# A change to a kernel

A Trainium2 kernel in raw Bass. Each change is traced through the code before it is run; then its result is given, and at the end why.

## The inputs

From the reference program:

~~~python
D_MODEL = 2048
BATCH = 1
SEQ = 256
DEPTH = 1
CHUNK = 64
Q_BLOCK = 128
ROPE_THETA = 10000.0
EPS = 1e-6
MIX_WIDTH = D_MODEL
HEAD_DIM = 128
A_WIDTH = MIX_WIDTH // 2
B_WIDTH = MIX_WIDTH - A_WIDTH
A_HEADS = A_WIDTH // HEAD_DIM
B_HEADS = B_WIDTH // HEAD_DIM
IDX_HEADS = 16
IDX_DIM = 64
TOPK_MAX = 256
SPLITS = (A_WIDTH, A_WIDTH, A_WIDTH, A_WIDTH, IDX_HEADS * IDX_DIM, IDX_DIM, IDX_HEADS,
          B_WIDTH, B_WIDTH, B_WIDTH, B_WIDTH)
N_IN = sum(SPLITS)
GRID_W = 64
N_Q_HEADS = 8
N_KV_HEADS = 2
Q_PER_KV = N_Q_HEADS // N_KV_HEADS
ATTN_W = N_Q_HEADS * HEAD_DIM
KV_W = N_KV_HEADS * HEAD_DIM
HYENA_W = D_MODEL - ATTN_W
HYENA_GROUPS = 8
HYENA_ORDER = 2
SHORT_TAPS = 3
FILTER_EMB = 33
FILTER_HIDDEN = 64
DECAY_TARGET = 1e-2
FAST_DECAY_PCT = 0.3
SLOW_DECAY_PCT = 1.5
IN_W = (HYENA_ORDER + 1) * HYENA_W + ATTN_W + 2 * KV_W + 2 * D_MODEL
D_FF = -(-8 * D_MODEL // (3 * 256)) * 256
_drawn_inputs = setup_inputs
def setup_inputs(seed=0):
    out = dict(first_inputs(seed))
    for name, value in second_inputs(seed + 1).items():
        if name != "x":
            out[name + "_2"] = value
    return out
def setup_inputs(seed=0):
    import zlib
    import numpy as np
    out = dict(_drawn_inputs(seed))
    spreads = {}
    factors = {'ada_b': 3.035,
     'norm_g': 7.099,
     'q_norm_g': 8.0,
     'k_norm_g': 8.0,
     'idx_k_norm_g': 8.0,
     'hgrn_lb_logits': 8.0,
     'hgrn_norm_g': 26.101,
     'b_gate_2': 64.0,
     'hy_conv_b_2': 51.432,
     'flt_b1_2': 64.0,
     'flt_b2_2': 64.0,
     'flt_b3_2': 64.0,
     'flt_freq_2': 64.0,
     'q_norm_g_2': 46.018,
     'k_norm_g_2': 37.933,
     'mix_norm_g_2': 3.631,
     'flt_w1_2': 8.0,
     'flt_w2_2': 8.0,
     'flt_w3_2': 8.0,
     'flt_w4_2': 8.0,
     'ffn_norm_g_2': 8.0}
    for name, (base, spread) in spreads.items():
        noise = np.random.default_rng([zlib.crc32(name.encode()), seed]).standard_normal(out[name].shape)
        drawn = base * np.exp(spread * noise) if base else spread * noise
        out[name] = jnp.asarray(drawn.astype(out[name].dtype))
    for name, factor in factors.items():
        out[name] = (out[name] * factor).astype(out[name].dtype)
    return out
~~~

## The kernel

This version passes the check below. Parts that the changes do not touch are left out, as marked.

~~~python
import itertools
import math
from contextlib import ExitStack
import numpy as np
import concourse.bass as bass
from concourse import mybir
from concourse.alu_op_type import AluOpType as ALU
F32 = mybir.dt.float32
F32R = mybir.dt.float32r
I32 = mybir.dt.int32
ACT = mybir.ActivationFunctionType
AX = mybir.AxisListType
P = 128
SEQ = 256
TT = SEQ // P
D = 2048
KT = D // P
# ... lines 18 to 20 left out
A_W = 1024
# ... lines 22 to 27 left out
R_Q = I_W + IDX_H
R_F, R_I, R_G = R_Q + A_W, R_Q + 2 * A_W, R_Q + 3 * A_W
N_IN = R_G + A_W
# ... lines 31 to 38 left out
EMB, HID = 33, 64
FK = 3
# ... lines 41 to 44 left out
PARTS = CK // HT
HRING = 4
FT_MAIN = 32
NEG = -1.0e30
ADA_GATE = 4
ADA_RING = 6
H1_TURNED = (13, 14, 15)
SPREAD_AT = 12
ADA_AT = (2, 0, 1, 1, 1, 1, 1, 1)
FIRST_CHUNKS_AT = (15, 17, 19, 21)
N_ADA = 3 * D // GW
REPLACED = -3.4e38
MASKED = -3.0e38
PI_1, PI_2, PI_3 = 3.140625, 9.67502593994140625e-4, 1.509957990978376432e-7
ROUND = 12582912.0
SIN_C = (-1.6666666666666666e-1, 8.333333333333333e-3, -1.984126984126984e-4, 2.755731922398589e-6,
         -2.505210838544172e-8, 1.6059043836821613e-10)
ROWS_A = (("norm_g", KT), ("mix_norm_g_2", KT), ("ffn_norm_g_2", KT), ("hy_conv_w_2", 72))
ROWS_B = (("hy_conv_b_2", 24), ("hy_bias_2", 8), ("ada_b", 2 * KT), ("hgrn_norm_g", 1), ("hgrn_lb_logits", 2 * A_W // P))
C_NORM, C_MIX, C_FFN, C_CW, C_CB, C_HB, C_AB, C_HG, C_LB = 0, KT, 2 * KT, 3 * KT, P, P + 24, P + 32, P + 32 + 2 * KT, P + 33 + 2 * KT
IQ_W = (GW + IDX_D + IDX_H) // 2
GROUPS_IN = ([(R_F + GW * q, GW) for q in range(2)] + [(R_Q + GW * q, GW) for q in range(2)]
             + [(R_I + GW * q, GW) for q in range(2)] + [(I_Q + GW + IQ_W, IQ_W), (I_Q + GW, IQ_W), (I_Q, GW)]
             + [(A_Q + GW * q, GW) for q in range(8)]
             + [(R_G + GW * q, GW) for q in range(2)])
IN_F, IN_RQ, IN_RI, IN_S, IN_IQ, IN_Q, IN_K, IN_V, IN_AG, IN_RG = 0, 2, 4, 6, 7, 9, 11, 13, 15, 17
F_AT = 19
D_AT = (25, 29, 33, 40)
TURN_AT = (36, 47)
HEAD_AT = 50
OUT_AT = HEAD_AT + 2 * NH + 5
GATE_AT = [20 + 7 * i // 2 for i in range(4 * ADA_GATE)]
GATE_SUM_AT = 82
INDEX_AT = (86, 90, 104)
QK_AT = 117
K_SCALED_AT = (118, 124)
K_LATE_AT = 121
K_LATE_STEP = 3
AT_AT = 124
MIX_AT = 146
LEAD = 3
STREAMS = ("v", "x1", "x0")
GROUPS_I2 = ([(HY * p + GW * q, GW) for p in (2, 1, 0) for q in range(2)] + [(B_Q + GW * q, GW) for q in range(3)]
# ... lines 88 to 103 stand in the diff
Y_AT = 132
YA_AT = 133
class Gemm:
    chunks = 0
    groups_before = 0
    def __init__(self, sources, k_tiles, groups, columns=None, halved=False):
        self.halved = halved
        self.sources, self.cpg, self.groups, self.columns = sources, k_tiles // CK, groups, columns
        self.parts = PARTS * self.cpg
        self.c0, self.g0 = Gemm.chunks, Gemm.groups_before
        self.n0 = PARTS * self.c0
        Gemm.chunks += self.cpg * groups
        Gemm.groups_before += groups
    def source(self, j):
        v, c0 = self.sources[j % len(self.sources)]
        return v, self.columns[j][0] if self.columns else c0 + GW * (j // len(self.sources))
    def width(self, j):
        return self.columns[j][1] if self.columns else GW
    def part(self, j, n=0):
        if self.halved and j < 2:
            half, rest = divmod(n, self.parts // 2)
            return self.n0 + self.parts * half + self.parts // 2 * j + rest
        return self.n0 + self.parts * j + n
    def last(self, j):
        return self.part(j, self.parts - 1)
    def end(self):
        return self.part(self.groups)
class Spare:
    def __init__(self, work):
        self.work, self.left, self.since, self.over = work, 0.0, 0, False
    def step(self, part, share=1e9):
        self.left = min(self.left + share, max(share, 1.2))
        while not self.over and self.left > 0 and self.since <= part:
            x = next(self.work, None)
            if x is None:
                self.over = True
            elif isinstance(x, int):
                self.since = x
            else:
                self.left -= x
    def rest(self):
        for _ in self.work:
            pass
        self.over = True
def build(nc, a, out):
    Gemm.chunks = Gemm.groups_before = 0
    ctx = ExitStack()
    with ctx:
# ... lines 152 to 156 left out
        qaT = sb("qaT", [P, NH, SEQ], F32, st)
# ... lines 158 to 163 left out
        x_res = sb("x_res", [P, TT, D])
# ... lines 165 to 219 left out
        sb("weights_below", [P, HRING * HT * GW], F32, st)
        sc_pT1 = sb("sc_pT1", [P, 4, TT, P], F32, st)
        st.close()
        st = ExitStack()
        sb("attention_below", [P, HRING * HT * GW], F32, st)
        sc_s = sb("sc_s", [P, 4, SEQ], F32, st)
        sc_p = sb("sc_p", [P, 4, SEQ], F32, st)
        sc_pT = sb("sc_pT", [P, 4, TT, P], F32, st)
        st.close()
        st = ExitStack()
        sb("taps_below", [P, HRING * HT * GW], F32, st)
        hf = sb("hf", [P, TT, HY], F32, st)
        hb = sb("hb", [P, TT, HY], F32, st)
        st.close()
        ring_end = ctx.enter_context(nc.sbuf_tensor("ring_room", [P, 2 * HRING * HT * GW], F32))
        st = ExitStack()
        h_hi = sb("h_hi", [P, KT, SEQ], F32R, st)
        h_lo = sb("h_lo", [P, KT, SEQ], F32R, st)
        st.close()
        st = ExitStack()
        sb("mod_rows_below", [P, KT - 4, SEQ], F32, st)
        mod_rows = sb("mod_rows", [P, 2, GW], F32, st)
        st.close()
        h_room = ctx.enter_context(nc.sbuf_tensor("h_room", [P, 2 * KT * SEQ], F32))
        st = ExitStack()
        raw = sb("raw", [P, RING, CK, GW], F32, st)
        st.close()
        raw_lo = sb("raw_lo", [P, RING, CK, GW], F32R)
        st = ExitStack()
        sb("hbuf_below", [P, TT, D], F32, st)
        rows_a = sb("rows_a", [P, P], F32, st)
        rows_b = sb("rows_b", [P, P], F32, st)
        w1_rows = sb("w1_rows", [EMB, P], F32, st)
        st.close()
        st = ExitStack()
        proj = sb("proj", [P, TT, N_IN], F32, st)
        trig = sb("trig", [P, 2, TT, 96], F32, st)
        gains = sb("gains", [P, 4, HD], F32, st)
        st.close()
        gate_raw = [proj[:, c, A_Q:A_Q + CK * GW].rearrange("p (k n) -> p k n", k=CK) for c in range(2)]
        lb, lb_cols = proj[:, :, I_Q:I_Q + A_W], cols[:, C_LB:C_LB + 2 * A_W // P].rearrange("p (q c) -> p q c", q=2)
        ada_raw = [proj[:, t, c:c + 2 * A_W] for t, c in ((0, R_Q), (0, R_I), (1, R_Q), (1, R_I), (1, A_Q), (1, A_V))]
        kc = proj[:, :, R_F:R_F + A_W]
        lf = ka = proj[:, :, A_G:A_G + A_W]
        qa = proj[:, :, R_G:R_G + A_W]
        decays = [proj[:, q // 2, A_V + (q % 2) * GW:A_V + (q % 2) * GW + GW] for q in range(4)]
        sq_junk = proj[:, 1, R_I + 2 * HD:R_I + 3 * HD]
# ... lines 267 to 272 stand in the diff
        sc_s1 = sc_r
        sc_p1 = proj[:, 1, I_Q:I_Q + A_W].rearrange("p (a n) -> p a n", a=4)
        sel_add = sc_i
        sn_filter = xtmp[:].rearrange("p a n -> p (a n)")[:, 0:5 * P].rearrange("p (a n) -> p a n", a=5)
        st = ExitStack()
        proj_r = sb("proj_r", [P, TT, N_IN], F32R, st)
        st.close()
        lf_hi = proj_r[:, :, I_Q:I_Q + A_W]
        st = ExitStack()
        hbuf = sb("hbuf", [P, TT, D], F32, st)
        st.close()
        st = ExitStack()
        proj2 = sb("proj2", [P, TT, N_IN2], F32, st)
        ax = sb("ax", [P, 2, TT, HD // 2], F32, st)
        gains2 = sb("gains2", [P, 2, HD], F32, st)
        dft = sb("dft", [P, 2, TT, SEQ], F32, st)
        turns2 = sb("turns2", [P, 2, HD], F32, st)
        sq_junk2 = sb("sq_junk2", [P, HD], F32, st)
        st.close()
        st = ExitStack()
        hid_hi = sb("hid_hi", [P, FT_MAIN, SEQ], F32R, st)
        hid_lo = sb("hid_lo", [P, FT_MAIN, SEQ], F32R, st)
        act_t = sb("act_t", [P, 3, TT, GW], F32, st)
        st.close()
        gate_bias_slot = [gate[:, 2 * GW + q * GW:2 * GW + q * GW + GW] for q in range(2)]
        decay = proj2[:, :, B_G:B_G + HY]
        kc_f, ks_f = (proj2[:, :, B_G + (2 + q) * HY:B_G + (3 + q) * HY] for q in range(2))
        z_tok = proj2[:, :, 0:HY]
        x0T = [proj2[:, c // 4, HY + (c % 4) * SEQ:HY + (c % 4) * SEQ + SEQ] for c in range(8)]
        q2T, k2T, v2 = (proj2[:, :, c:] for c in (B_Q, B_K, B_V))
        w4 = gate
        dft_t = gate[:, 0:2 * TT * SEQ].rearrange("p (a t n) -> p a t n", a=2, t=TT)
        merged = proj2[:, :, 0:D]
        y_t = [proj2[:, c // 4, D + (c % 4) * SEQ:D + (c % 4) * SEQ + SEQ] for c in range(8)]
        ps = [ctx.enter_context(nc.psum_tensor(f"ps{i}", [P, TT, GW], F32)) for i in range(2)]
        pm = [ctx.enter_context(nc.psum_tensor(f"pm{i}", [P, GW], F32)) for i in range(4)]
        mod_sums, mod_turns = (ps[1][:, 1], pm[3]), (ps[1][:, 0], pm[3])
        w1v = a["w_in"].rearrange("a (c k p) n -> (a c) p k n", k=CK, p=P)
        w2v = a["w_in_2"].rearrange("a (c k p) n -> (a c) p k n", k=CK, p=P)
        def view(name):
            return a[name].rearrange("a (c k p) n -> (a c) p k n", k=CK, p=P)
        g_in = Gemm([(w1v, 0)], KT, len(GROUPS_IN), GROUPS_IN, halved=True)
        g_o = Gemm([(view("w_out"), 0)], KT, 4)
        g_i2 = Gemm([(w2v, 0)], KT, len(GROUPS_I2), GROUPS_I2)
# ... lines 317 to 346 left out
        def stream(sp, gm, beside=None):
            for j in range(2 if gm.halved else 0, gm.groups):
                for c in range(gm.cpg):
                    load(sp, gm, j, c)
                if beside is not None:
                    beside(j)
        def load(sp, gm, j, c):
            k = gm.part(j, PARTS * c) // PARTS
            if k >= RING:
                sp.wait_ge(mm_done, PARTS * (k + 1 - RING))
            v, o = gm.source(j)
            sp.dma_start(raw[:, k % RING, :, 0:gm.width(j)], v[c][:, :, o:o + gm.width(j)]).then_inc(landed[k % RING], 16)
# ... lines 359 to 375 left out
        def multiply_group(pe, gm, j, stat, before=None, beside=None, rows=False, ns=None):
# ... lines 377 to 416 left out
        def multiply(pe, gm, stat, before=None, beside=None):
            for j in range(gm.groups):
                multiply_group(pe, gm, j, stat, before if j == 0 else None, beside)
        filled = sem("filled")
# ... lines 421 to 427 left out
        def bank(pe, key, reader):
            u = len(order)
            if u == EARLY_UNITS + 1:
                pe.wait_ge(sig("mod_ready"), 2)
# ... lines 432 to 447 left out
        def sig(name):
            if name not in signals:
                signals[name] = sem(name)
            return signals[name]
# ... lines 452 to 465 left out
        def mix_rows_of(u):
            return proj[:, :, (A_Q if u < 4 else R_Q) + 2 * HD * (u % 4):][:, :, 0:2 * HD]
        AT_STEPS = [(t, NH // 2 * half + h) for half in range(2) for t in range(TT) for h in range(NH // 2)]
# ... lines 469 to 476 left out
        def _(pe):
# ... lines 478 to 492 left out
            def turn_vectors():
                pe.wait_ge(sig("rows_in"), 16 * 12)
                pe.wait_ge(sig("rows_clear"), 3)
                for key, t_, n in (("ra", rows_a, P), ("rb", rows_b, P)):
                    nc.tensor.transpose(bank(pe, key, "v")[:, 0:n], t_[:], ident[:]).then_inc(filled, 1)
                nc.tensor.transpose(bank(pe, "w1", "v")[:, 0:EMB], w1_rows[:], ident[0:EMB, 0:EMB]).then_inc(filled, 1)
            pe.wait_ge(sig("c_silu"), 1)
            pe.wait_ge(sig("sums_clear"), 2)
            def sum_rows(i):
                half, k = divmod(i, KT)
                pe.wait_ge(ada_landed[i % ADA_RING], 16 * (i // ADA_RING + 1))
                for q in range(CK):
                    m = mm(mod_sums[half][CHUNK // 2 * q:CHUNK // 2 * q + 1, :], c_sig[:, k:k + 1],
                           ada_raw[i % ADA_RING][:, q * GW:q * GW + GW], start=(k == 0), stop=(k == KT - 1), skip_group_check=True)
                m.then_inc(ada_used, 1)
            def turn_sums(half):
                pe.wait_ge(sig("mod_read"), half + 1)
                for q in range(CK):
                    m = nc.tensor.transpose(mod_turns[half][:, q * P:q * P + P], mod_rows[:, half, q * P:q * P + P], ident[:])
                m.then_inc(sig("mod_turned"), 1)
            for i in range(KT):
# ... lines 514 to 521 left out
                if i in H1_TURNED:
                    pe.wait_ge(sig("h1_rows"), 1)
# ... lines 524 to 565 left out
            def turn_scaled(n):
                for x, (name, src) in enumerate((("qa", qa), ("ka", ka), ("qb", proj[:, :, R_Q:R_Q + A_W]))):
# ... lines 568 to 571 left out
            def inside(h):
                pe.wait_ge(sig("decays"), 16)
                evacuated(pe, g_in, IN_RI + h // 4)
                for q in range(2):
                    b = bank(pe, ("ds", h, q), "v")
                    part = slice(CHUNK * q, CHUNK * q + CHUNK)
                    for t in range(TT - q):
                        m = mm(b[:, t * HD:t * HD + HD], kc[part, t, h * HD:h * HD + HD],
                               proj[part, t, R_I + h * HD:R_I + h * HD + HD])
# ... lines 581 to 589 left out
            def recur(h):
# ... lines 591 to 593 left out
                for t in range(TT):
                    mm(b[:, t * HD:t * HD + HD], at_buf[:, TT * (h % 2) + t], proj[:, t, R_I + h * HD:R_I + h * HD + HD])
# ... lines 596 to 601 left out
            def index():
                for u in range(IDX_H // 4):
                    yield INDEX_AT[0] + u // 2
                    pe.wait_ge(sig("qi_roped"), 1)
                    turn_heads_unit("qi", proj[:, :, I_Q:I_Q + A_W], u, "a")
# ... lines 607 to 630 left out
            def attend_beside():
                for x, (name, c0) in enumerate((("q", A_Q), ("k", A_K))):
                    for u in range(NH // 2 if x == 0 else NH // 4):
                        yield QK_AT + 3 * x + u // 2
                        pe.wait_ge(sig("qk_roped"), x + 1)
                        turn_heads_unit(name, proj[:, :, c0:c0 + A_W], u, "a")
                drained(("k", NH // 4 - 1))
                n = len(AT_STEPS)
                for i in range(n + 6):
                    yield AT_AT + i
                    if 0 <= i - K_LATE_STEP < NH // 4:
                        pe.wait_ge(sig("qk_roped"), 3)
                        turn_heads_unit("k", proj[:, :, A_K:A_K + A_W], NH // 4 + i - K_LATE_STEP, "a")
# ... lines 644 to 655 left out
                    if 0 <= i - 6 < n:
# ... lines 657 to 659 left out
                        for c in range(t + 1):
                            m = mm(b[:, 0:HD], sc_pT1[:, (i - 6) % 4, c], proj[:, c, A_V + h * HD:A_V + h * HD + HD],
# ... lines 662 to 671 left out
            def block_one():
# ... lines 673 to 678 left out
                yield from rows_turned("h2", x_res, H2_PARTS, lambda u: pe.wait_ge(sig("h2_added"), u // 2 + 1))
# ... lines 680 to 694 left out
            for j in range(2):
                for n in range(g_in.parts // 2):
                    for i in itertools.islice(left, ADA_AT[g_in.part(j, n)]):
                        sum_rows(i)
                    if j == 1 and n == 0:
                        pe.wait_ge(sig("mod_ready"), 1)
# ... lines 701 to 715 left out
            def filter_spectrum():
                for n in range(2):
                    yield i2(LAYER_AT[n])
                    pe.wait_ge(sig(f"sin{n + 1}"), 1)
                    mm(bank(pe, ("layer", n), "v")[:, 0:P], w23[:, n], h3T[:]).then_inc(filled, 1)
                for n in range(4):
                    yield i2(TAPS_AT + n)
# ... lines 723 to 726 left out
                    for odd, t in ((1, 0), (0, 1), (0, 0), (1, 1)):
                        part = slice(HID * t, HID * t + HID)
# ... lines 729 to 732 left out
                yield i2(NORM_AT)
# ... lines 734 to 738 left out
                for i in range(8):
                    yield i2(SPEC_AT + i)
# ... lines 741 to 746 left out
            def hyena():
# ... lines 748 to 760 left out
                for i in range(8):
                    yield i2(ZSPEC_AT + i + 2 * (i // 4))
# ... lines 763 to 766 left out
                for c in range(8):
                    yield i2(CONV_AT + c)
# ... lines 769 to 820 left out
            def block_two():
                yield from rows_turned("mg", merged, MG_PARTS, lambda u: pe.wait_ge(sig("merged_rows"), u // 2 + 1))
                yield from rows_turned("h3", x_res, H3_PARTS, lambda u: evacuated(pe, g_o2, u // 2))
# ... lines 824 to 856 left out
        def _(dve):
# ... lines 858 to 868 left out
            def sine(sn, dst, arg, w, cos_w, last):
                n_, m_, r_, r2, q_ = (sn[:, q, 0:w] for q in range(5))
# ... lines 871 to 885 left out
                link(v.tensor_scalar(q_, r2, SIN_C[5], None, ALU.mult))
                yield 1.0
                for c in SIN_C[4::-1]:
                    link(v.scalar_tensor_tensor(q_, q_, c, r2, ALU.add, ALU.mult))
                    yield 0.5
                link(v.tensor_tensor(q_, q_, r_, ALU.mult))
                link(v.tensor_tensor(q_, q_, r_, ALU.add))
# ... lines 893 to 901 left out
                last(v.tensor_tensor(dst, q_, m_, ALU.mult))
# ... lines 903 to 947 left out
            def normalise(name):
# ... lines 949 to 953 left out
                for t in range(TT):
                    link(v.tensor_scalar(hbuf[:, t], x_res[:, t], hs[:, 0, t:t + 1], None, ALU.mult))
# ... lines 956 to 1001 left out
            for t_ in (rows_a, rows_b):
                v.memset(t_[:], 0.0).then_inc(sig("rows_clear"), 1)
# ... lines 1004 to 1012 left out
            v.tensor_copy(w1T[:, 0, 0:EMB], content(dve, "w1", "v")[:, 0:EMB]).then_inc(used["v"], 1)
            drained("w1")
            w_, wh_, wl_ = (w1T[:, q, 0:EMB] for q in range(3))
# ... lines 1016 to 1044 left out
            ki = proj[:, :, I_K:I_K + IDX_D].rearrange("p t (h d) -> p t h d", d=IDX_D)
# ... lines 1046 to 1052 left out
            def modulation(half):
                dve.wait_ge(ada_used, KT * (half + 1))
                v.tensor_copy(mod_rows[:, half], mod_sums[half][:, :]).then_inc(sig("mod_read"), 1)
                dve.wait_ge(sig("mod_turned"), half + 1)
                m, c = (x.rearrange("p (s h q j) -> p s h q j", s=2, h=2, q=2)[:, :, half] for x in (mod_cols[:], cols[:, C_AB:C_AB + 2 * KT]))
                for s_ in range(2):
                    turned = mod_turns[half][:, :].rearrange("p (j q r) -> p q j r", j=CK, q=CK)[:, 2 * s_:2 * s_ + 2, :, 0]
                    link(v.tensor_tensor(m[:, s_], turned, c[:, s_], ALU.add))
                k = slice(KT // 2 * half, KT // 2 * half + KT // 2)
                v.scalar_tensor_tensor(g_col[:, k], mod_cols[:, KT:2 * KT][:, k], 1.0, cols[:, C_NORM:C_NORM + KT][:, k], ALU.add, ALU.mult)\
                 .then_inc(sig("mod_ready"), 1)
                dve.wait_ge(sig("mod_ready"), half + 1)
            for half in range(2):
                modulation(half)
                for n in range(KT // 4 * half, KT // 4 * half + KT // 4):
                    low(dve, g_in, 0, n)
                    low_of_first(n)
                for n in range(KT // 4) if half == 0 else ():
# ... lines 1071 to 1088 left out
            def recurrence():
                for t in range(TT):
                    yield F_AT + 2 * t
                    dve.wait_ge(sig("rf_sig"), 1)
                    f = proj[:, t, R_F:R_F + A_W]
# ... lines 1094 to 1106 left out
                for m, (n, t) in enumerate(((0, 0), (0, 1), (1, 0), (1, 1))):
# ... lines 1108 to 1111 left out
                    qc = proj[:, t, R_Q + n * GW:R_Q + n * GW + GW]
# ... lines 1113 to 1117 left out
                for h in range(NH + 1):
# ... lines 1119 to 1141 left out
                    if h >= 1:
                        yield HEAD_AT + 2 * h + 1 + LEAD
                        b = content(dve, ("oT", h - 1), "v")
                        v.tensor_copy(heads(proj, R_Q)[:, :, h - 1], b[:, 0:TT * HD].rearrange("p (t d) -> p t d", d=HD))\
                         .then_inc(used["v"], 1)
                drained(("oT", NH - 1))
                dve.sem_inc(sig("or_ready"), 1)
# ... lines 1149 to 1191 left out
            def attend_beside():
                n = len(AT_STEPS)
                for i in range(n + 6):
# ... lines 1195 to 1206 left out
                    if i >= 6:
# ... lines 1208 to 1213 left out
                        v.scalar_tensor_tensor(heads(proj, A_Q)[:, t, h], b[:, 0:HD], rs[:, x:x + 1],
                                               heads(proj, A_G)[:, t, h], ALU.mult, ALU.mult).then_inc(used["v"], 1)
# ... lines 1216 to 1218 left out
            def gate_recurrence(n):
                evacuated(dve, g_in, IN_RG + n)
                for t in range(TT):
                    for h in range(4 * n, 4 * n + 4):
                        o = heads(proj, R_Q)[:, t, h]
                        i = v.scalar_tensor_tensor(o, o, ho[:, t, h:h + 1], heads(proj, R_G)[:, t, h], ALU.mult, ALU.mult)
# ... lines 1225 to 1251 left out
            def queries_and_keys():
# ... lines 1253 to 1256 left out
                link(v.tensor_scalar(iw[:], proj[:, :, I_W:I_W + IDX_H], IDX_H ** -0.5, None, ALU.mult))
# ... lines 1258 to 1262 left out
                def turn_queries(h):
                    for t in range(TT):
                        rotate(heads(proj, I_Q, IDX_H, IDX_D)[:, t, h:h + 8], cos_i[:, t], sin_i[:, t])
# ... lines 1266 to 1279 left out
                for x, (c0, j0) in enumerate(((A_Q, IN_Q), (A_K, IN_K))):
                    def turn_half(q):
                        for t in range(TT):
                            rotate_gained(heads(proj, c0)[:, t, 4 * q:4 * q + 4], x, t)
# ... lines 1284 to 1324 left out
            def residual(gm, name, gated):
                def step(j):
                    pair = multiplied(dve, gm, j)
                    o = slice(GW * j, GW * j + GW)
                    x = x_res[:, :, o]
# ... lines 1330 to 1352 left out
            def filter_taps():
                yield i2(SINE_AT[0])
                dve.wait_ge(sig("f_cols_in"), 16 * 8)
                dve.wait_ge(sig("z_used"), EMB // FK)
                yield from hidden_layer(0)
                for n in range(1, 3):
                    yield i2(SINE_AT[n])
                    yield from hidden_layer(n)
                dve.wait_ge(sig("decay_in"), 16)
                for i in range(4 * TT):
                    yield i2(TAPS_AT + i // 2 + LEAD)
# ... lines 1364 to 1369 left out
                yield i2(ABS_AT)
                link(v.memset(hb[0:1, 0], 0.0))
                w4v = w4[:].rearrange("p (t n) -> p t n", t=TT)
                for t in range(TT):
                    v.scalar_tensor_tensor(w4v[:, t], hf[:, t], -1.0, hf[:, t], ALU.mult, ALU.max).then_inc(v_chain, 1)
                    links[0] += 1
                    yield i2(ABS_AT + 3 * t + 1)
                    link(v.scalar_tensor_tensor(decay[:, t], hb[:, t], -1.0, hb[:, t], ALU.mult, ALU.max))
                    yield i2(ABS_AT + 3 * t + 2)
                    link(v.tensor_tensor(decay[:, t], decay[:, t], w4v[:, t], ALU.add))
                    yield i2(ABS_AT + 3 * t + 3)
                link(v.tensor_tensor(decay[:, 0], decay[:, 0], decay[:, 1], ALU.add))
                dve.sem_inc(sig("abs_ready"), 1)
                for t in range(TT):
                    link(v.tensor_tensor(w4v[:, t], hf[:, t], hb[:, t], ALU.subtract))
                    yield i2(ABS_AT + 2 * t + 7)
                    link(v.tensor_tensor(hf[:, t], hf[:, t], hb[:, t], ALU.add))
                    yield i2(ABS_AT + 2 * t + 8)
                    link(v.tensor_copy(hb[:, t], w4v[:, t]))
                dve.sem_inc(sig("taps_ready"), 1)
                yield i2(NORM_AT + LEAD)
# ... lines 1391 to 1394 left out
                for i in range(4):
                    yield i2(SPEC_AT + 2 * i + 1 + LEAD)
# ... lines 1397 to 1408 left out
            def hyena():
# ... lines 1410 to 1453 left out
                for at, step in ((1, lambda: slots(("zspec", 0, 0), hf, 0, 0)), (3, lambda: slots(("zspec", 0, 1), hb, 0, 1)),
# ... lines 1455 to 1458 left out
                    yield i2(ZSPEC_AT + at + LEAD)
                    step()
                for c in range(8):
                    yield i2(CONV_AT + c + LEAD)
# ... lines 1463 to 1641 left out
            for t in range(TT):
# ... lines 1643 to 1646 left out
                x = x_res[:, t, GW * j:GW * j + GW]
                v.tensor_tensor(x, ps[pair_of(g_d, j)][:, t], x, ALU.add).then_inc(sig("last_rows"), 1)
        @block.scalar
        def _(act):
# ... lines 1651 to 1658 left out
            def squares(name, j):
                for t in range(TT):
                    if j or t:
                        act.wait_ge(sig(name + "_sq"), TT * j + t)
                    s.activation(xtmp[:, 0:2].rearrange("p a n -> p (a n)"), x_res[:, t, j * GW:j * GW + GW], ACT.Square,
# ... lines 1664 to 1709 left out
            act.dma_start(w1_rows[:, 0:HID], a["flt_w1_2"][0]).then_inc(sig("rows_in"), 16)
            act.dma_start(w1_rows[:, HID:P], a["flt_w1_2"][0]).then_inc(sig("rows_in"), 16)
            act.wait_ge(sig("rows_clear"), 3)
            for t_, names in ((rows_a, ROWS_A), (rows_b, ROWS_B)):
                o = 0
                for name, n in names:
                    act.dma_start(t_[o:o + n, :], rows(name, n)).then_inc(sig("rows_in"), 16)
                    o += n
            act.dma_start(x_res[:], a["x"].rearrange("a (t p) n -> p (a t) n", p=P)).then_inc(sig("x_in"), 16)
            act.wait_ge(sig("c_in"), 16)
            s.activation(c_sig[:], c_col[:], ACT.Silu).then_inc(sig("c_silu"), 1)
            act.dma_start(inv_f[:], a["inv_f"][0].partition_broadcast(P)).then_inc(sig("rope_in"), 16)
# ... lines 1722 to 1732 left out
            act.wait_ge(sig("mod_ready"), 1)
# ... lines 1734 to 1738 left out
            act.wait_ge(sig("mod_ready"), 2)
# ... lines 1740 to 1742 left out
            for q, name in enumerate(("q_norm_g", "k_norm_g", "idx_k_norm_g", "hgrn_norm_g")):
                w = IDX_D if q == 2 else HD
                act.dma_start(gains[:, q, 0:w], a[name][0].partition_broadcast(P)).then_inc(sig("gains_in"), 16)
# ... lines 1746 to 1751 left out
            def read_in(j):
# ... lines 1753 to 1756 left out
                f = ACT.Sigmoid if j < IN_RQ else ACT.Silu if j < IN_RI or j >= IN_AG else ACT.Copy
                i = s.activation(proj[:, :, o:o + w], pair[:, :, 0:w], f)
                i.then_inc(evac[pair_of(g_in, j)], 1)
                if j == IN_RQ - 1:
                    for q in range(2):
                        evacuated(act, g_in, IN_F + q)
                    act.sem_inc(sig("rf_sig"), 1)
            def recurrence():
                for t in range(TT):
                    yield F_AT + 4 + t
                    act.wait_ge(sig("f_ready"), t + 1)
                    s.activation(lf[:, t], kc[:, t], ACT.Ln).then_inc(sig("lf_ready"), 1)
                    act.wait_ge(sig("lf_ready"), t + 1)
                    act.wait_ge(sig("f_ready"), TT)
                    s.activation(lf_hi[:, t], lf[:, t], ACT.Copy).then_inc(sig("lf_highs"), 1)
                yield D_AT[0] - 1 + LEAD
                b = content(act, "dec", "a")
                s.activation(dec[:].rearrange("p h c -> p (h c)"), b[:, 0:4 * NH], ACT.Exp).then_inc(used["a"], 1)
                for m, (n, t) in enumerate(((0, 0), (0, 1), (1, 0), (1, 1))):
                    if m == 3:
                        yield from heads_turned(0)
                    yield D_AT[m] + LEAD
                    if m:
                        act.wait_ge(sig("scaled"), 4 * m)
                    b = content(act, ("D", t, n, 0), "a")
                    s.activation(decays[0], b[:, :], ACT.Exp).then_inc(sig("decays"), 1)
                    s.activation(decays[1], b[:, :], ACT.Exp, scale=-1.0).then_inc(used["a"], 1)
                    for j in (1, 2):
                        yield D_AT[m] + j + LEAD
                        b = content(act, ("D", t, n, j), "a")
                        s.activation(decays[j + 1], b[:, :], ACT.Exp).then_inc(used["a"], 1)
                    act.wait_ge(used["a"], units[("D", t, n, 2)][2])
                    act.sem_inc(sig("decays"), 3)
                yield from heads_turned(1)
                yield OUT_AT
                act.wait_ge(sig("or_ready"), 1)
                act.dma_start(sc_i[:], a["adm"]).then_inc(sig("adm_in"), 16)
                for t in range(TT):
                    yield OUT_AT + t
                    s.activation(qa[:, t], proj[:, t, R_Q:R_Q + A_W], ACT.Square).then_inc(sig("or_sq"), 1)
                yield OUT_AT + LEAD + 2
                act.wait_ge(sig("or_ms"), 1)
                s.activation(ho[:], ho[:], ACT.Sqrt).then_inc(sig("or_root"), 1)
            def head_unit(name, dst, u):
# ... lines 1801 to 1806 stand in the diff
                        head_unit(name, dst, u)
            def index():
                for u in range(IDX_H // 4):
                    yield INDEX_AT[0] + u // 2 + LEAD
                    head_unit("qi", qiT, u)
                yield INDEX_AT[0] + 2 + LEAD
                b = content(act, ("ki", 0), "a")
                s.activation(kiT[:], b[:, 0:SEQ], ACT.Copy).then_inc(used["a"], 1)
                n = 0
                for t in range(TT):
                    nk = P * (t + 1)
                    for j in range(IDX_H // 2):
                        yield INDEX_AT[1 + t] + j + LEAD
                        b = content(act, ("ix", t, j), "a")
                        if n >= 2:
                            act.wait_ge(sig("relu_used"), n - 1)
                        s.activation(sc_r[:, 2 * (n % 2):2 * (n % 2) + 2, 0:nk],
                                     b[:, :].rearrange("p (r n) -> p r n", r=2)[:, :, 0:nk], ACT.Relu,
                                     scale=IDX_D ** -0.5).then_inc(used["a"], 1)
                        act.wait_ge(used["a"], units[("ix", t, j)][2])
                        act.sem_inc(sig("relu_done"), 1)
                        n += 1
            def attend_beside():
                for x, (name, dst) in enumerate((("q", qT1), ("k", kT1))):
                    for u in range(NH // 2 if x == 0 else NH // 4):
                        yield QK_AT + 3 * x + u // 2 + LEAD
                        head_unit(name, dst, u)
                n = len(AT_STEPS)
                for i in range(n + 2):
                    yield AT_AT + i + LEAD + 1
                    if 0 <= i - (K_LATE_STEP - 1) < NH // 4:
                        head_unit("k", kT1, NH // 4 + i - (K_LATE_STEP - 1))
                    if i < n:
                        act.wait_ge(sig("at1_scores"), i + 1)
                        if i >= 4:
                            turned_by(("at1", "w", i - 4))
                        s.activation(sc_p1[:, i % 4, 0:at_keys(i)], sc_s1[:, i % 4, 0:at_keys(i)], ACT.Exp,
                                     bias=nm[:, i:i + 1], accum_out=rs[:, i:i + 1]).then_inc(sig("at1_weights"), 1)
                    if i >= 2:
                        x = i - 2
                        b = content(act, ("at1", "w", x), "a")
                        if x >= 4:
                            turned_by(("at1", "o", x - 4))
                        s.activation(sc_pT1[:, x % 4].rearrange("p c n -> p (c n)")[:, 0:at_keys(x)], b[:, 0:at_keys(x)],
                                     ACT.Copy).then_inc(used["a"], 1)
            def norms():
                yield g_in.part(IN_S + 2, 1)
                roots("ki", (hn[:, 0:TT],))
                for x, (c0, j0) in enumerate(((A_Q, IN_Q), (A_K, IN_K))):
                    for q in range(2):
                        yield g_in.part(j0 + q + 1, HRING - 1)
                        evacuated(act, g_in, j0 + q)
                        for h in range(4 * q, 4 * q + 4):
                            for t in range(TT):
                                i = s.activation(sq_junk, heads(proj, c0)[:, t, h], ACT.Square,
# ... lines 1862 to 1869 left out
                for h in range(NH):
                    half, r = divmod(h, NH // 2)
                    if r == 0:
                        yield K_SCALED_AT[half]
                        act.wait_ge(sig("k_turned"), half + 1)
                    for t in range(TT):
                        k = heads(proj, A_K)[:, t, h]
# ... lines 1877 to 1879 left out
                    if r == 1:
                        yield K_SCALED_AT[half] + 1
# ... lines 1882 to 1908 left out
            act.dma_start(gains2[:, 0], a["q_norm_g_2"][0].partition_broadcast(P)).then_inc(sig("ax_in"), 16)
            act.dma_start(gains2[:, 1], a["k_norm_g_2"][0].partition_broadcast(P)).then_inc(sig("ax_in"), 16)
# ... lines 1911 to 1934 left out
            def filter_spectrum():
# ... lines 1936 to 1941 left out
                for t in range(TT):
                    act.dma_start(w4[t * HID:t * HID + HID, :], a["flt_w4_2"][0]).then_inc(sig("w4_in"), 16)
                for i in range(4):
                    yield i2(SPEC_AT + 2 * i + LEAD)
# ... lines 1946 to 1952 left out
            def hyena():
# ... lines 1954 to 1959 left out
                for i in range(4):
                    yield i2(ZSPEC_AT + 2 * i + 2 * (i // 2) + LEAD)
# ... lines 1962 to 1964 left out
                yield i2(CONV_AT - 2)
# ... lines 1966 to 2045 left out
                        pair = multiplied(act, g_f, 2 * g)
                        if g == 0:
                            act.wait_ge(sig("h3_scale"), 1)
                        for t in range(TT):
                            i = s.activation(act_t[:, act_slot(g), t], pair[:, t], ACT.Silu, scale=rr[:, 1, t:t + 1])
                            if t == 0:
                                i.then_inc(a_chain, 1)
                                links[0] += 1
                        i.then_inc(evac[pair_of(g_f, 2 * g)], 1)
            for j in range(g_d.groups):
                for n in range(g_d.parts):
                    high(act, g_d, j, n)
                    if j == 0 and n - HRING + 1 in REST_AT:
                        act_highs(main + REST_AT.index(n - HRING + 1))
        @block.sync
        def _(sp):
            ada_v = a["ada_w"][0].rearrange("(p k) n -> p k n", k=KT)
            ada_h = ada_v[:, :, 0:2 * D].rearrange("p k (s h n) -> p k h s n", s=2, h=2)
            for i in range(2 * KT):
                half, k = divmod(i, KT)
                if i >= ADA_RING:
                    sp.wait_ge(ada_used, i - ADA_RING + 1)
                sp.dma_start(ada_raw[i % ADA_RING].rearrange("p (s n) -> p s n", s=2), ada_h[:, k, half]).then_inc(ada_landed[i % ADA_RING], 16)
                if i in FIRST_CHUNKS_AT:
                    x = FIRST_CHUNKS_AT.index(i)
                    load(sp, g_in, x // 2, x % 2)
            for j in range(2):
                for c in (2, 3):
                    load(sp, g_in, j, c)
                if j == 0:
                    sp.dma_start(tri[:], a["tri"]).then_inc(sig("masks_in"), 16)
                    sp.dma_start(causal[:], a["causal"]).then_inc(sig("masks_in"), 16)
                    sp.dma_start(ind[:], a["ind"]).then_inc(sig("masks_in"), 16)
            def beside_in(j):
                if 4 <= j < 8:
                    name = ("flt_b1_2", "flt_b2_2", "flt_b3_2", "flt_freq_2")[j - 4]
                    for hf_ in range(2):
                        sp.dma_start(f_cols[hf_ * HID:hf_ * HID + HID, j - 4:j - 3], a[name].rearrange("a n -> n a"), allow_slow_non_contiguous=True)\
                          .then_inc(sig("f_cols_in"), 16)
                if j in (8, 9):
                    sp.wait_ge(sig("w23_clear"), 1)
                    for hf_ in range(2):
                        r = slice(hf_ * HID, hf_ * HID + HID)
                        sp.dma_start(w23[r, j - 8, r], a[("flt_w2_2", "flt_w3_2")[j - 8]][0]).then_inc(sig("w23_in"), 16)
                if j == g_in.groups - 1:
                    sp.wait_ge(filled, units[("at1", "s", len(AT_STEPS) - 1)][0] + 1)
                    sp.dma_start(x_res[:], a["x"].rearrange("a (t p) n -> p (a t) n", p=P)).then_inc(sig("x_again"), 16)
            stream(sp, g_in, beside_in)
            def beside_i2(j):
                for g in (j - I2_G,) if j >= I2_G else ():
                    if g >= 2:
                        evacuated(sp, g_i2, j - 2)
                    else:
                        sp.wait_ge(sig("taps_ready"), 1)
                    o = g * GW
                    sp.dma_start(gate_bias_slot[g % 2], a["b_gate_2"][0, o:o + GW].partition_broadcast(P))\
                      .then_inc(sig(f"bias_in{g % 2}"), 16)
            stream(sp, g_o)
            stream(sp, g_i2, beside_i2)
            for gm in (g_b, g_o2, g_f, g_d):
                stream(sp, gm)
            out_rows = out.rearrange("a (t p) n -> p (a t) n", p=P)
            for j in range(g_d.groups):
                o = slice(GW * j, GW * j + GW)
                if j < g_d.groups - 1:
                    evacuated(sp, g_d, j)
                    sp.dma_start(out_rows[:, :, o], x_res[:, :, o]).then_inc(sig("out_written"), 16)
                else:
                    for t in range(TT):
                        sp.wait_ge(sig("last_rows"), t + 1)
                        sp.dma_start(out_rows[:, t, o], x_res[:, t, o]).then_inc(sig("out_written"), 16)
            sp.wait_ge(sig("out_written"), 16 * (g_d.groups + TT - 1))
        @block.gpsimd
        def _(pool):
            g = nc.gpsimd
# ... lines 2121 to 2133 stand in the diff
                                  ((e_, e_, p_, ALU.subtract), (s_, acc, p_, ALU.add), (q_, zl, wh, ALU.mult)),
                                  ((e_, e_, q_, ALU.add), (b_, s_, acc, ALU.subtract)),
                                  ((q_, zh, wl, ALU.mult), (d_, s_, b_, ALU.subtract), (t_, p_, b_, ALU.subtract)),
                                  ((e_, e_, q_, ALU.add), (d_, acc, d_, ALU.subtract)),
                                  ((q_, zl, wl, ALU.mult), (t_, t_, d_, ALU.add)),
                                  ((e_, e_, q_, ALU.add),),
                                  ((t_, t_, e_, ALU.add),),
                                  ((acc, s_, t_, ALU.add),)):
                        for o, x, y, op in stage:
                            g.tensor_tensor(o, x, y, op).then_inc(sig("sum_step"), 1)
                            n += 1
                        pool.wait_ge(sig("sum_step"), n)
                pool.sem_inc(sig("z_used"), 1)
# ... lines 2147 to 2155 stand in the diff
INPUTS = ["x", "c", "positions", "ada_w", "ada_b", "norm_g", "w_in", "q_norm_g", "k_norm_g", "idx_k_norm_g",
          "hgrn_lb_logits", "hgrn_norm_g", "w_out", "mix_norm_g_2", "w_in_2", "b_gate_2", "hy_conv_w_2", "hy_conv_b_2",
          "flt_w1_2", "flt_b1_2", "flt_w2_2", "flt_b2_2", "flt_w3_2", "flt_b3_2", "flt_w4_2", "flt_freq_2", "hy_bias_2",
          "q_norm_g_2", "k_norm_g_2", "w_br_hyena_2", "w_br_attn_2", "w_out_2", "ffn_norm_g_2", "w_ffn_gate_2",
          "w_ffn_up_2", "w_ffn_down_2"]
GRID_W = 64
ROPE_THETA = 10000.0
def libm_sincos(a):
    y = a.astype(np.float64)
    n = np.rint(y * (2 / np.pi)).astype(int)
    x = y - n * float.fromhex("0x1.921FB54442D18p0")
    x2 = x * x
    sn = x + x * x2 * float.fromhex("-0x1.555545995a603p-3") + x * x2 * x2 * (
        float.fromhex("0x1.1107605230bc4p-7") + x2 * float.fromhex("-0x1.994eb3774cf24p-13"))
    cs = 1 + x2 * float.fromhex("-0x1.ffffffd0c621cp-2") + x2 * x2 * float.fromhex("0x1.55553e1068f19p-5") + x2 * x2 * x2 * (
        float.fromhex("-0x1.6c087e89a359dp-10") + x2 * float.fromhex("0x1.99343027bf8c3p-16"))
    q = n & 3
    sin = np.select([q == 0, q == 1, q == 2], [sn, cs, -sn], -cs)
    cos = np.select([q == 0, q == 1, q == 2], [cs, -sn, -cs], sn)
    return sin.astype(np.float32), cos.astype(np.float32)
def split12(x):
    t = x * np.float32(4097)
    hi = t - (t - x)
    return hi, x - hi
def constants():
    f = np.float32
    pos = np.arange(SEQ, dtype=f)
    t = pos / f(SEQ - 1)
    bands = (EMB - 1) // 2
    s = np.arange(bands, dtype=f) / f(bands - 1)
    fb = f(1e-4) * (1 - s) + f(bands - 1) * s
    fb[-1] = bands - 1
    sin, cos = libm_sincos((f(2.0 * math.pi) * pos / f(SEQ))[:, None] * fb[None, :])
    z = np.concatenate([t[:, None], cos, -sin], axis=1).astype(f)
    z = z.reshape(TT, P, EMB).transpose(0, 2, 1)
    hi, lo = split12(z)
    max_d, min_d = math.log(1e-2) / 0.3, math.log(1e-2) / 1.5
    deltas = np.abs(np.linspace(min_d, max_d, HY)).astype(f)
    inv = [(ROPE_THETA ** (-np.arange(h, dtype=f) / f(h)).astype(np.float64)).astype(f) for h in (HD // 2, IDX_D // 2)]
    ax_inv = (ROPE_THETA ** (-np.arange(0, HD // 2, 2, dtype=f) / f(HD // 2)).astype(np.float64)).astype(f)
    tok = np.arange(SEQ)
    ang = np.concatenate([(tok // GRID_W).astype(f)[:, None] * ax_inv, (tok % GRID_W).astype(f)[:, None] * ax_inv], 1)
    ax_sin, ax_cos = libm_sincos(ang)
# ... lines 2199 to 2236 left out
~~~

## The check

Each version is built for the chip and then run in the instruction-level simulator with its race detector on. The run must end, and the outputs must be finite and agree with the reference within bounds. A version can fail by a data race, a semaphore race, a deadlock, NaN or inf, wrong values, a read of memory that it has not written, or a refusal by the build. The simulator fills memory that was never written with NaN and refuses most reads of bytes that still belong to an earlier tile.

## Change 1, to the kernel above

~~~diff
--- before.py
+++ after.py
@@ -88,16 +88,17 @@
              + [(B_G + GW * q, GW) for q in range(2 * D // GW)])
 PLACE_I2 = [0, GW, HY, HY + GW, 0, GW] + [c for c, _ in GROUPS_I2[6:]]
 I2_V, I2_X1, I2_X0, I2_Q, I2_KV, I2_G = 0, 2, 4, 6, 8, 9
-SINE_AT = (22, 33, 45)
-LAYER_AT = (31, 42)
+Z_FIRST = 2
+SINE_AT = (12, 23, 34)
+LAYER_AT = (20, 31)
 STREAM_AT = ((10, 12, 18, 20), (26, 28, 34, 36), (42, 44, 50, 52))
-TAPS_AT = 54
-ABS_AT = 61
-NORM_AT = 69
-SPEC_AT = 72
+TAPS_AT = 44
+ABS_AT = 51
+NORM_AT = 59
+SPEC_AT = 62
 Z_AT = 56
-ZSPEC_AT = 80
-CONV_AT = 100
+ZSPEC_AT = 72
+CONV_AT = 92
 ROTATE_AT = 72
 QK2_AT = 86
 AT2_AT = 93
@@ -267,6 +268,8 @@
         z_k = [proj[:, 0, R_F:R_F + 9 * P].rearrange("p (q k n) -> p q k n", q=3, k=FK),
                proj[:, 1, R_F:R_F + 9 * P].rearrange("p (q k n) -> p q k n", q=3, k=FK)]
         f_tmp = proj[:, 0, R_F + 9 * P:R_F + 16 * P].rearrange("p (q n) -> p q n", q=7)
+        z_first = [x_res[:, t, 0:9 * P].rearrange("p (q k n) -> p q k n", q=3, k=FK) for t in range(TT)]
+        f_first = x_res[:, 0, 9 * P:16 * P].rearrange("p (q n) -> p q n", q=7)
         sc_r = proj[:, 0, I_Q:I_Q + A_W].rearrange("p (a n) -> p a n", a=4)
         sc_w = proj[:, 1, I_Q:I_Q + TT * SEQ].rearrange("p (t n) -> p t n", t=TT)
         top8 = proj[:, 1, I_Q + TT * SEQ:I_Q + TT * SEQ + 8 * TT].rearrange("p (t n) -> p t n", t=TT)
@@ -1801,6 +1804,8 @@
                 b = content(act, (name, u), "a")
                 s.activation(dst[:, 2 * u:2 * u + 2].rearrange("p h n -> p (h n)"), b[:, :], ACT.Copy).then_inc(used["a"], 1)
             def heads_turned(n):
+                if n == 0:
+                    act.wait_ge(sig("z_used"), Z_FIRST)
                 for x, (name, dst) in enumerate((("qa", qaT), ("ka", kaT), ("qb", qbT))):
                     for u in (2 * n, 2 * n + 1):
                         yield TURN_AT[n] + x + LEAD
@@ -2121,13 +2126,13 @@
             def embedding(e):
                 for half in range(TT):
                     z = a["z"][half][:, FK * e:FK * e + FK]
-                    pool.dma_start(z_k[e % 2][half * HID:half * HID + HID], z.partition_broadcast(HID)).then_inc(sig(f"z_in{e % 2}"), 16)
+                    pool.dma_start((z_first if e < Z_FIRST else z_k)[e % 2][half * HID:half * HID + HID], z.partition_broadcast(HID)).then_inc(sig(f"z_in{e % 2}"), 16)
             def filter_sum(e):
                 pool.wait_ge(sig(f"z_in{e % 2}"), 32 * (e // 2 + 1))
-                p_, e_, s_, b_, d_, t_, q_ = (f_tmp[:, q] for q in range(7))
+                p_, e_, s_, b_, d_, t_, q_ = ((f_first if e < Z_FIRST else f_tmp)[:, q] for q in range(7))
                 acc = h3T[:]
                 for j in range(FK):
-                    z_, zh, zl = (z_k[e % 2][:, q, j] for q in range(3))
+                    z_, zh, zl = ((z_first if e < Z_FIRST else z_k)[e % 2][:, q, j] for q in range(3))
                     w_, wh, wl = (w1T[:, q, e * FK + j:e * FK + j + 1].to_broadcast([P, P]) for q in range(3))
                     n = 17 * (FK * e + j)
                     for stage in (((p_, z_, w_, ALU.mult), (e_, zh, wh, ALU.mult)),
@@ -2147,9 +2152,15 @@
             pool.wait_ge(sig("w1_split"), 1)
             g.memset(h3T[:], 0.0).then_inc(sig("h3_clear"), 1)
             pool.wait_ge(sig("h3_clear"), 1)
+            pool.wait_ge(sig("h1_rows"), 1)
+            pool.wait_ge(sig("mod_ready"), 2)
+            for e in range(Z_FIRST):
+                embedding(e)
+            for e in range(Z_FIRST):
+                filter_sum(e)
             pool.wait_ge(sig("or_ready"), 1)
-            embedding(0)
-            for e in range(EMB // FK):
+            embedding(Z_FIRST)
+            for e in range(Z_FIRST, EMB // FK):
                 if e + 1 < EMB // FK:
                     embedding(e + 1)
                 filter_sum(e)
~~~

### Trace

1. Hunks, in order.
 - Constants: `Z_FIRST = 2` is new. SINE, LAYER, TAPS, ABS, NORM, SPEC, ZSPEC and CONV move 8 to 11 parts earlier. STREAM_AT, Z_AT, ROTATE_AT, QK2_AT and AT2_AT stay.
 - `z_first` and `f_first` are new views of `x_res`.
 - `heads_turned(0)` on ScalarE gains a wait, `z_used >= 2`.
 - `embedding` and `filter_sum` choose the new views for e = 0 and 1.
 - The Pool queue runs e = 0, 1 after `h1_rows >= 1` and `mod_ready >= 2`, and runs e = 2..10 after `or_ready`.

2. Extents. `x_res` is [P, 2, 2048]. `z_first[0]` takes words 0..1151 of row 0, `f_first` takes 1152..2047, and `z_first[1]` takes 0..1151 of row 1. 9P = 3·3·128 = 1152 and 7P = 896, so every view fits and none overlaps. They are plain F32 SBUF slices with the shapes of the old ones, which GpSimd and its DMAs may use.

3. Are bytes of `z_first` or `f_first` read before they are written? For e = 0 two DMAs, on partitions 0..63 and 64..127, fill `z_first[0]`, and both raise `z_in0` by 16. The wait is 32·(0//2+1) = 32. For e = 1 the wait is `z_in1 >= 32`. Within a sum, p_ and e_ are written in stage one, s_ and q_ in stage two, and b_, d_ and t_ later, each before use. No NaN source appears here.

4. Semaphore counts over the split loop. `embedding(2)` raises `z_in0` from 32 to 64, and e = 2 waits for 32·2 = 64. Trip e = 2 issues `embedding(3)`, taking `z_in1` to 64, the value e = 3 waits for. At e = 10 `z_in0` reaches 6·32 = 192 and the wait is 32·6 = 192; no e = 11 is issued. The next DMA on a semaphore comes only after the sum that waited for the previous pair, so two pairs never share one in flight. That meets the Trainium skill's DMA page, which warns that two DMAs in flight on one semaphore can satisfy a partial count.

5. `sum_step`: the stages hold 2+3+2+3+2+2+1+1+1 = 17 operations, and `n = 17 * (FK * e + j)` starts at 0 for e = 0 and at 102 for e = 2. No other operation was put between, so the numbers stay continuous. `z_used` still ends at 11, which is what `dve.wait_ge(sig("z_used"), EMB // FK)` needs. All its increments come from Pool in order, each behind a full `sum_step` wait.

6. Buffer reuse in the old views. `embedding(2)` writes `z_k[0]` and `embedding(3)` writes `z_k[1]`, both after `or_ready`, as e = 0 and 1 did before. Trip e = 3 issues `embedding(4)` into `z_k[0]` after `filter_sum(2)` has waited for its last operation. `f_tmp` is first written in e = 2, also after `or_ready`.

7. Who still reads `x_res` when Pool overwrites it? `normalise` reads it into `hbuf` with `link(v.tensor_scalar(hbuf[:, t], x_res[:, t], hs...))`, and the squares on ScalarE feed `hs` earlier. PE turns all of h1 behind `pe.wait_ge(sig("h1_rows"), 1)`, so that value must stand for finished rows, both t included. The increment itself is left out. The x values are then needed only after `x_again`.

8. Can `x_again` race with the scratch? SP waits for the last ("at1","s") unit in `filled`. That unit needs heads turned by ScalarE, later on ScalarE's queue than `heads_turned(0)`, which now waits `z_used >= 2`. Pool's second increment follows both z DMAs and all operations on `x_res`. The chain Pool, ScalarE, PE, SP is complete.

9. Which tiles share bytes with `x_res`? `qaT` is allocated on the stack `st` just before `x_res`, and the new wait sits in front of exactly the writes to `qaT`, `kaT` and `qbT`. It runs on entering the generator, before the first yield, so every head copy follows it. Writes by VectorE for the heads come after `inside(h)`, where PE waits `decays >= 16`. ScalarE adds 4 for each m, so 16 needs m = 3, which follows `heads_turned(0)`. Those writes are ordered too. The rest of the layout (158 to 163) and the low part of `lf` are left out.

10. Could the new ScalarE wait close a cycle? Pool needs `w1_split`, `h1_rows` and `mod_ready >= 2`. VectorE produces all of them before or during the first group: `modulation(1)` needs `ada_used >= 32` from PE and PE's turn. None needs ScalarE work past part 38, where the wait stands. `embedding` waits for nothing. The next Pool wait on another engine, `or_ready`, comes after both `z_used` increments, so no cycle forms.

11. `h3T` and `w1T` are now read early. The memset is waited for through `h3_clear`, and `w1_split` precedes it. Both tiles already had to live from that point to the late sums, so nothing may overwrite them between. Accumulation order e = 0..10 is unchanged, so the values are too.

12. Moved filter stages. Gaps: SINE to LAYER 8 and 8, LAYER to next SINE 3 and 3, last SINE to TAPS 10, TAPS to ABS 7, ABS to NORM 8, NORM to SPEC 3, SPEC to ZSPEC 10. SINE at 12 still has its `z_used` wait, and TAPS keeps `decay_in`. `sin1`, `sin2`, `abs_ready` and `taps_ready` still connect the engines, so stage positions are issue places, not the only ordering.

13. Does the earlier filter meet other users of its bytes? `decay` covers the first two gate groups, which end near parts 80 and 88, so earlier use gives more room. `kc_f`/`ks_f` cover gate groups ending near 112 and later; CONV now ends near 99+LEAD. Bias slots wait `taps_ready`. Leaving the `hf`/`hb` half earlier relieves the second attention at 93.

14. Bank order: TAPS at 44..47 now falls among STREAM units at 44, 50 and 52. Would a reader's order differ from PE's? Earlier LAYER units at 31 and 42 already lay among stream units, and TAPS at 54..57 beside Z at 56, TAPS and Z with the same LEAD between filling and reading. The merging code is left out, so this stays the least visible point; the printed lines show no inversion. Z at 56 still precedes ZSPEC at 72 in one generator.

15. Weighing. The riskiest new access is Pool's scratch in `x_res`. Its start is closed by `pool.wait_ge(sig("h1_rows"), 1)` and its end by `act.wait_ge(sig("z_used"), Z_FIRST)`. Counts and lifetimes agree; unseen aliases and reader order on shared banks leave some doubt. The forecast is that the version should pass.

Verdict before the run: it passes the check (chance of passing: 75 in 100).

### Result

The version passed the check.

## Why change 1 passed

A near version failed with a data race:

~~~text
RaceCondition: Single-core race (core 0)
WRITE(qaT) without proper synchronization with prior op READ(x_res) which is Pool instruction #117, but this WRITE is only synchronized with Pool instructions through #4.
Prior Instruction I-17902 :  PL TensorTensor wait:S[z_in0]>=64 out=[dt.float32@x_res_set+1152:[[4096, 128], [1, 128]]] in=[dt.float32@x_res_set:[[4096, 128], [1, 128]], dt.float32@w1T_set+6:[[108, 128], [0, 128]]] op=AluOpType.mult  update:S[sum_step]++1
Current Instruction I-14615 : ACT Activation wait:S[filled]>=22 out=[dt.float32@qaT_set:[[2048, 128], [1, 512]]] in=[dt.float32@pm0_set:[[512, 128], [1, 512]], 0, 1, 0] func=ActivationFunctionType.Copy  update:S[used_a]++1
~~~

From that version to this one:

~~~diff
--- before.py
+++ after.py
@@ -89,4 +89,5 @@
 PLACE_I2 = [0, GW, HY, HY + GW, 0, GW] + [c for c, _ in GROUPS_I2[6:]]
 I2_V, I2_X1, I2_X0, I2_Q, I2_KV, I2_G = 0, 2, 4, 6, 8, 9
+Z_FIRST = 2
 SINE_AT = (12, 23, 34)
 LAYER_AT = (20, 31)
@@ -265,6 +266,9 @@
         decays = [proj[:, q // 2, A_V + (q % 2) * GW:A_V + (q % 2) * GW + GW] for q in range(4)]
         sq_junk = proj[:, 1, R_I + 2 * HD:R_I + 3 * HD]
-        z_k = [x_res[:, t, 0:9 * P].rearrange("p (q k n) -> p q k n", q=3, k=FK) for t in range(TT)]
-        f_tmp = x_res[:, 0, 9 * P:16 * P].rearrange("p (q n) -> p q n", q=7)
+        z_k = [proj[:, 0, R_F:R_F + 9 * P].rearrange("p (q k n) -> p q k n", q=3, k=FK),
+               proj[:, 1, R_F:R_F + 9 * P].rearrange("p (q k n) -> p q k n", q=3, k=FK)]
+        f_tmp = proj[:, 0, R_F + 9 * P:R_F + 16 * P].rearrange("p (q n) -> p q n", q=7)
+        z_first = [x_res[:, t, 0:9 * P].rearrange("p (q k n) -> p q k n", q=3, k=FK) for t in range(TT)]
+        f_first = x_res[:, 0, 9 * P:16 * P].rearrange("p (q n) -> p q n", q=7)
         sc_r = proj[:, 0, I_Q:I_Q + A_W].rearrange("p (a n) -> p a n", a=4)
         sc_w = proj[:, 1, I_Q:I_Q + TT * SEQ].rearrange("p (t n) -> p t n", t=TT)
@@ -1801,4 +1805,6 @@
                 s.activation(dst[:, 2 * u:2 * u + 2].rearrange("p h n -> p (h n)"), b[:, :], ACT.Copy).then_inc(used["a"], 1)
             def heads_turned(n):
+                if n == 0:
+                    act.wait_ge(sig("z_used"), Z_FIRST)
                 for x, (name, dst) in enumerate((("qa", qaT), ("ka", kaT), ("qb", qbT))):
                     for u in (2 * n, 2 * n + 1):
@@ -2089,5 +2095,4 @@
                 if j == g_in.groups - 1:
                     sp.wait_ge(filled, units[("at1", "s", len(AT_STEPS) - 1)][0] + 1)
-                    sp.wait_ge(sig("z_used"), EMB // FK)
                     sp.dma_start(x_res[:], a["x"].rearrange("a (t p) n -> p (a t) n", p=P)).then_inc(sig("x_again"), 16)
             stream(sp, g_in, beside_in)
@@ -2122,11 +2127,11 @@
                 for half in range(TT):
                     z = a["z"][half][:, FK * e:FK * e + FK]
-                    pool.dma_start(z_k[e % 2][half * HID:half * HID + HID], z.partition_broadcast(HID)).then_inc(sig(f"z_in{e % 2}"), 16)
+                    pool.dma_start((z_first if e < Z_FIRST else z_k)[e % 2][half * HID:half * HID + HID], z.partition_broadcast(HID)).then_inc(sig(f"z_in{e % 2}"), 16)
             def filter_sum(e):
                 pool.wait_ge(sig(f"z_in{e % 2}"), 32 * (e // 2 + 1))
-                p_, e_, s_, b_, d_, t_, q_ = (f_tmp[:, q] for q in range(7))
+                p_, e_, s_, b_, d_, t_, q_ = ((f_first if e < Z_FIRST else f_tmp)[:, q] for q in range(7))
                 acc = h3T[:]
                 for j in range(FK):
-                    z_, zh, zl = (z_k[e % 2][:, q, j] for q in range(3))
+                    z_, zh, zl = ((z_first if e < Z_FIRST else z_k)[e % 2][:, q, j] for q in range(3))
                     w_, wh, wl = (w1T[:, q, e * FK + j:e * FK + j + 1].to_broadcast([P, P]) for q in range(3))
                     n = 17 * (FK * e + j)
@@ -2150,6 +2155,11 @@
             pool.wait_ge(sig("h1_rows"), 1)
             pool.wait_ge(sig("mod_ready"), 2)
-            embedding(0)
-            for e in range(EMB // FK):
+            for e in range(Z_FIRST):
+                embedding(e)
+            for e in range(Z_FIRST):
+                filter_sum(e)
+            pool.wait_ge(sig("or_ready"), 1)
+            embedding(Z_FIRST)
+            for e in range(Z_FIRST, EMB // FK):
                 if e + 1 < EMB // FK:
                     embedding(e + 1)
~~~

The weak point is the lifetime of Pool's scratch in `x_res`. The message shows that `qaT` lies over the same bytes, and ScalarE writes `qaT` in `heads_turned(0)`. The near version kept all eleven sums there and ran them after only `h1_rows` and `mod_ready`. Its message names a Pool multiply with `z_in0 >= 64`, output at `x_res` word 1152 and weight column 6. That is e = 2, j = 0, operand `p_`. The write of `qaT` waited only for `filled >= 22`, which orders it with Pool no further than instruction #4.

Here only e = 0 and 1 use `z_first` and `f_first`. ScalarE runs `act.wait_ge(sig("z_used"), Z_FIRST)` before its first copy into `qaT`. Pool raises `z_used` only after its full `sum_step` wait, so value 2 covers both DMA pairs and all 102 operations. Sums 2 to 10 return to `proj` behind `or_ready`, as in the kernel before the change. The same chain lets the reload of `x_res` do without the near version's wait for eleven: SP waits for a late score unit, which depends on ScalarE work queued after the new wait.

The deciding rule, that reuse of shared bytes by another engine needs a semaphore path from the last access, fits the message and agrees with the Trainium skill's overview page.

The trace in hindsight. The forecast was right. Steps 8 and 9 decided it: they put the new wait in front of the `qaT` writes and carried it on to the `x_again` reload. The message confirms the overlap that step 9 inferred from allocation order. The recount agrees: 17 operations per term, 102 before e = 2, `z_in0` reaching 192, `decays` reaching 16 with m = 3. Step 7 (where `h1_rows` is raised), step 9's remark on VectorE writes after `inside(h)`, and step 14 (merging of bank users) rested partly on left-out lines. The pass settles those doubts for the simulator only; a chip run was not run.

To carry over. When scratch work moves early into a buffer that looks idle, find every tile allocated over the same bytes and check that each later writer waits for the last scratch access, not only that the scratch's start is ordered. Splitting the work needs that check for each part in its own buffer.
